# A change to a kernel

A Trainium2 kernel in Tile for eight cores. Each change is traced through the code before it is run; then its result is given, and at the end why.

## The inputs

From the reference program:

~~~python
D_MODEL = 2048
BATCH = 1
SEQ = 256
DEPTH = 2
N_A_LAYERS = DEPTH // 2
N_B_LAYERS = DEPTH - N_A_LAYERS
RMS_EPS = 1e-6
L2_EPS = 1e-6
NEG_INF = -1e30
FORCE_SCORE = 1e4
GDN_QK_HEADS = 16
GDN_V_HEADS = 32
GDN_HEAD_DIM = 128
GDN_QK_DIM = GDN_QK_HEADS * GDN_HEAD_DIM
GDN_V_DIM = GDN_V_HEADS * GDN_HEAD_DIM
GDN_CONV_DIM = 2 * GDN_QK_DIM + GDN_V_DIM
GDN_CONV = 4
GDN_CHUNK = 64
GDN_IN_DIM = GDN_CONV_DIM + GDN_V_DIM + 2 * GDN_V_HEADS
NSA_HEADS = 16
NSA_KV_GROUPS = 4
NSA_HEADS_PER_GROUP = NSA_HEADS // NSA_KV_GROUPS
NSA_HEAD_DIM = 128
NSA_Q_DIM = NSA_HEADS * NSA_HEAD_DIM
NSA_IN_DIM = NSA_Q_DIM + 3 * NSA_HEADS
NSA_KV_DIM = 6 * NSA_KV_GROUPS * NSA_HEAD_DIM
CMP_BLOCK = 32
CMP_STRIDE = 16
CMP_HIDDEN = 256
SEL_BLOCK = 64
SEL_COUNT = 16
WINDOW = 512
Q_BLOCK = 128
SEL_RATIO = SEL_BLOCK // CMP_STRIDE
SEL_OVERLAP_W = (1.0, 2.0, 2.0, 2.0, 1.0)
FFN_HIDDEN = -(-8 * D_MODEL // (3 * 256)) * 256
kernel_name = "yoco_gdn_nsa_hybrid"
~~~

The reference program's inputs, by name, type and shape, before any split over the cores:

~~~text
x: bfloat16 [1, 256, 2048]
mixer_norm_g: bfloat16 [2, 2048]
ffn_norm_g: bfloat16 [2, 2048]
ffn_w_gate_up: bfloat16 [2, 2048, 11264]
ffn_w_down: bfloat16 [2, 5632, 2048]
gdn_w_in: bfloat16 [1, 2048, 12352]
gdn_conv_w: bfloat16 [1, 4, 8192]
gdn_a_log: bfloat16 [1, 32]
gdn_dt_bias: bfloat16 [1, 32]
gdn_out_norm_g: bfloat16 [1, 128]
gdn_w_out: bfloat16 [1, 4096, 2048]
kv_norm_g: bfloat16 [2048]
kv_w: bfloat16 [2048, 3072]
cmp_pos: bfloat16 [32, 128]
cmp_w1_k: bfloat16 [4096, 256]
cmp_w2_k: bfloat16 [256, 128]
cmp_w1_v: bfloat16 [4096, 256]
cmp_w2_v: bfloat16 [256, 128]
nsa_w_in: bfloat16 [1, 2048, 2096]
nsa_w_out: bfloat16 [1, 2048, 2048]
final_norm_g: bfloat16 [2048]
~~~

## The kernel

This version passes the check below. Parts that the changes do not touch are left out, as marked.

~~~python
import math
import ml_dtypes
import numpy as np
import concourse.bass as bass
from concourse import mybir
ACT = mybir.ActivationFunctionType
ALU = mybir.AluOpType
AX = mybir.AxisListType
BF = mybir.dt.bfloat16
F32 = mybir.dt.float32
HF = mybir.dt.float16
EIGHT = ("core_a", "core_b", "hbm")
GROUPS = [list(range(8))]
NEG = -1e30
EPS = 1e-6
KC = 16
# ... lines 17 to 22 left out
def level_masks():
# ... lines 24 to 26 left out
    for lv in range(7):
        b = 1 << lv
        out.append(((j // (2 * b) == i // (2 * b)) & ((j // b) % 2 == 0) & ((i // b) % 2 == 1)).astype(np.float32))
    return np.stack(out, 1)
def kernel(tc, ins, outs):
    nc = tc.nc
    pid = nc.partition_id()
    V, S, G, T = nc.vector, nc.scalar, nc.gpsimd, nc.tensor
# ... lines 35 to 39 left out
    ch_d = nc.inline_tensor(ch_np, name="const_f16")
    cf_np = np.concatenate([ident_np, tri_np, np.ones((128, 128), np.float32)], 1)
    cb_d = nc.inline_tensor(cb_np, name="const_bf")
    cf_d = nc.inline_tensor(cf_np, name="const_f32")
# ... lines 44 to 54 left out
    abf_np = np.concatenate([-cdist.reshape(128, 32), np.where(cval > 0, 0.0, NEG).reshape(128, 32), cval.reshape(128, 32)], 1).astype(np.float32)
    abb_d = nc.inline_tensor(abb_np, name="const_alibi")
    abf_d = nc.inline_tensor(abf_np, name="const_alibi_cmp")
    slope_np = (2.0 ** (-8.0 * np.arange(1, 17) / 16)).astype(np.float32).reshape(1, 16)
    slope_d = nc.inline_tensor(slope_np, name="const_slopes")
    wq = []
    def wdma(out, in_, depth=3):
        d = nc.sync.dma_start(out=out, in_=in_)
        wq.append(d.ins)
        if len(wq) > depth:
            tc.add_manual_dep(
                d.ins, wq[-1 - depth].name,
                mybir.DependencyInfo(mybir.DependencyClass.Sync, mybir.DependencyReason.DATA),
                reason="bounded weight queue",
            )
        return d
    def gather(out_t, in_ap):
        with tc.collective(replica_groups=GROUPS, shared_outs=[out_t[:]], sems=1) as cc:
            (recv,) = cc.sems
            inc = cc.remote_dma_broadcast_einops(out_t[:], in_ap, remote_sem=recv, repeat="R p f -> S p R f")
            cc.wait_inc(recv, inc, acquire=[out_t[:]])
    def mm(out, lhsT, rhs, start, stop):
        return T.matmul(out, lhsT=lhsT, rhs=rhs, start=start, stop=stop)
    w_in = ins["gdn_w_in"][0]
    w_out_g = ins["gdn_w_out"][0]
    gu = ins["ffn_w_gate_up"]
    dn = ins["ffn_w_down"]
    nsa_in = ins["nsa_w_in"][0]
    nsa_out = ins["nsa_w_out"][0]
    kvw = ins["kv_w"]
    x = ins["x"][0]
    from contextlib import ExitStack
    with ExitStack() as es:
        const = es.enter_context(tc.sbuf_pool(name="const", bufs=1))
        arena = es.enter_context(tc.sbuf_pool(name="arena", bufs=1))
        tp = es.enter_context(tc.sbuf_pool(name="tmp", bufs=2))
        pm = es.enter_context(tc.psum_pool(name="pmm", bufs=4))
        pt = es.enter_context(tc.psum_pool(name="ptr", bufs=2))
        ps_ = es.enter_context(tc.psum_pool(name="psm", bufs=2))
        def at_kb(kb, shape, dt, name):
            return arena.tile(shape, dt, name=name, offset=int(kb * 1024))
        FB = (141.5, 153.75)
        HB = (166.0, 170.125)
        def psum_mm(shape):
            t = pm.tile([128, 512], F32, name="mm")
            return t
        def psum_sm():
# ... lines 102 to 116 stand in the diff
        lmask = ch[:, 128:].rearrange("p (l i) -> p l i", l=7)
# ... lines 118 to 155 stand in the diff
        for k in range(0, 32, 8):
            wdma(W_out[:, k:k + 8, :], w_out_g[k * 128:(k + 8) * 128, :].rearrange("(k p) n -> p k n", p=128))
        def load_up(l, part):
            lo, n, kb = ((0, 384, 65.5), (384, 320, 89.5))[part]
            tiles = []
            for half in range(2):
                w = at_kb(kb + half * n / 32, [128, KC, n], BF, f"wgu{l}_{part}_{half}")
                wcols(w, gu[l], n, bass.ds(pid * 704 + (half * 5632 + lo), n))
                tiles.append(w)
            return tiles
        def load_down(l):
            wdn = at_kb(109.5, [128, 8, 6, 256], BF, f"wdn{l}")
            for r in range(8):
                wdma(wdn[:, r, 0:5, :], dn[l, r * 704:r * 704 + 640, :].rearrange("(i p) n -> p i n", p=128))
# ... lines 170 to 288 stand in the diff
                V.scalar_tensor_tensor(nt[:, h, :], pg[:, (h // 2) * 128:(h // 2 + 1) * 128], dd[:, h:h + 1], E[t][:, h, :], op0=ALU.mult, op1=ALU.mult)
            xm = at_kb(89.5 + 7 * t, [128, 7, 4, 128], HF, f"X{t}")
# ... lines 291 to 307 stand in the diff
            trw = psum_tr()
            for h in range(4):
                T.transpose(trw[:, h * 128:(h + 1) * 128], st[:, h, :], identh)
            wt = at_kb(FB[t] + 2, [128, 4, 128], HF, f"wt{t}_0")
# ... lines 312 to 360 stand in the diff
        KV = at_kb(0, [128, KC, 1072], BF, "KV")
        for slot, kind in ((0, 2), (1, 4), (4, 3), (5, 5)):
            for k in (0, 8):
                wdma(KV[:, k:k + 8, slot * 128:(slot + 1) * 128],
                     kvw[k * 128:(k + 8) * 128, bass.ds(g_idx * 128 + kind * 512, 128)].rearrange("(k p) n -> p k n", p=128))
        for k in (0, 8):
            wdma(KV[:, k:k + 8, 768:1024], nsa_in[k * 128:(k + 8) * 128, bass.ds(pid * 256, 256)].rearrange("(k p) n -> p k n", p=128))
        wdma(KV[:, :, 1024:1072], nsa_in[:, 2048:2096].rearrange("(k p) n -> p k n", p=128))
        for slot, kind in ((2, 0), (3, 1)):
            for k in (0, 8):
                wdma(KV[:, k:k + 8, slot * 128:(slot + 1) * 128],
                     kvw[k * 128:(k + 8) * 128, bass.ds(g_idx * 128 + kind * 512, 128)].rearrange("(k p) n -> p k n", p=128))
        posr = const.tile([32, 128], BF, name="posr")
        G.dma_start(out=posr[:], in_=ins["cmp_pos"][:, :])
        slp = const.tile([128, 2], F32, name="slp")
        wdma(slp[:], slope_d[0:1, bass.ds(pid * 2, 2)].broadcast_to([128, 2]))
# ... lines 377 to 453 stand in the diff
        def finish(t, p, gains, tag):
            nk = len(gains)
            F = nk * 256 + 2
            V.tensor_tensor(h_res[t][:], p, h_res[t][:], op=ALU.add)
            pay = tp.tile([128, F], BF, name=f"pay_{tag}_{t}", tag=f"pay{nk}_{t}", bufs=1)
            sq = tp.tile([128, 2, 128], BF, name="hsq", bufs=1)
            S.activation(sq[:], h_res[t][:], ACT.Square)
            for i, g0 in enumerate(gains):
                V.tensor_tensor(pay[:, i * 256:(i + 1) * 256].rearrange("p (j i) -> p j i", j=2), h_res[t][:],
                                gT[:, g0:g0 + 2].unsqueeze(2).broadcast_to([128, 2, 128]), op=ALU.mult)
            pq = psum_sm()
            for j in range(2):
                mm(pq[:, 0:1], sq[:, j, :], ones_b[:, 0:1], j == 0, j == 1)
            split(pay, F, pq[:, 0:1])
            hg = at_kb(HB[t] if nk == 1 else FB[t], [128, 8, F], BF, f"hg_{tag}_{t}")
            gather(hg, pay[:])
            return hg, nk
        def rstd_of(t, hg, nk):
            F = nk * 256 + 2
            r = tp.tile([128, 4], F32, name=f"rst{t}")
            V.reduce_sum(r[:, 0:1], hg[:, :, F - 2:F], axis=AX.XY)
            V.tensor_scalar(r[:, 1:2], r[:, 0:1], 1.0 / 2048, EPS, op0=ALU.mult, op1=ALU.add)
            G.tensor_tensor(r[:, 2:3], r[:, 1:2], mhalf[:, 0:1], op=ALU.pow)
            return r
        def chunk(hg, k, i=0):
            r, j = k // 2, k % 2
            return hg[:, r, i * 256 + j * 128:i * 256 + j * 128 + 128]
        def colmat(p, wtile, src):
            for j in range(2):
                n = len(src)
                for q, (wsl, rhs) in enumerate(src):
                    mm(p[:, j * 128:(j + 1) * 128], wtile(wsl, j), rhs, q == 0, q == n - 1)
        hg0 = []
        for t in range(2):
            p = psum_mm(None)
            colmat(p, lambda k, j: W_out[:, k, j * 128:(j + 1) * 128],
                   [(k, ogat[t][:, k // 4, (k % 4) * 128:(k % 4 + 1) * 128]) for k in range(32)])
            hg0.append(finish(t, p[:, 0:256].rearrange("p (j i) -> p j i", j=2), [16], "h0"))
        def ffn_up(t, hgn, wups, tag):
            hg, nk = hgn
            r = rstd_of(t, hg, nk)
            hs = tp.tile([128, 6, 128], HF, name=f"hs{t}", bufs=1)
            for (lo, n), (wg_, wu_) in zip(((0, 384), (384, 320)), wups):
                pg = psum_mm(None)
                pu = psum_mm(None)
                for k in range(KC):
                    mm(pg[:, 0:n], chunk(hg, k), wg_[:, k, :], k == 0, k == KC - 1)
                for k in range(KC):
                    mm(pu[:, 0:n], chunk(hg, k), wu_[:, k, :], k == 0, k == KC - 1)
                sg = tp.tile([128, 384], HF, name="sg")
                S.activation(sg[:, 0:n], pg[:, 0:n], ACT.Silu, scale=r[:, 2:3])
                hd = tp.tile([128, 384], HF, name="hd")
                V.scalar_tensor_tensor(hd[:, 0:n], pu[:, 0:n], r[:, 2:3], sg[:, 0:n], op0=ALU.mult, op1=ALU.mult)
                tr = psum_tr()
                for c in range(0, n, 128):
                    w = min(128, n - c)
                    T.transpose(tr[0:w, c:c + 128], hd[:, c:c + w], identh)
                full = n // 128
                i0 = lo // 128
                V.tensor_copy(hs[:, i0:i0 + full, :], tr[:, 0:full * 128].rearrange("p (c i) -> p c i", c=full))
                if n % 128:
                    V.memset(hs[64:128, 5, :], 0.0)
                    V.tensor_copy(hs[0:64, 5, :], tr[0:64, full * 128:full * 128 + 128])
            gt = at_kb(FB[t], [128, 8, 768], HF, f"hid_{tag}_{t}")
            gather(gt, hs[:].rearrange("p c i -> p (c i)"))
            return gt
        def hid_src(gt):
            src = []
            for r in range(8):
                for i in range(6):
                    np_ = 128 if i < 5 else 64
                    src.append(((r, i, np_), gt[0:np_, r, i * 128:(i + 1) * 128]))
            return src
        W1 = [at_kb(33.5, [128, 32, 256], BF, "w1k"), at_kb(49.5, [128, 32, 256], BF, "w1v")]
        for i, nm in enumerate(("cmp_w1_k", "cmp_w1_v")):
            for k in range(0, 32, 8):
                wdma(W1[i][:, k:k + 8, :], ins[nm][k * 128:(k + 8) * 128, :].rearrange("(r d) h -> d r h", d=128))
        W2 = const.tile([128, 2, 2, 128], BF, name="w2")
        for i, nm in enumerate(("cmp_w2_k", "cmp_w2_v")):
            wdma(W2[:, i, :, :], ins[nm].rearrange("(t p) d -> p t d", p=128))
        gts = [ffn_up(t, hg0[t], (up0a, up0b), "f0") for t in range(2)]
        abb = at_kb(107.5, [128, 512], BF, "abb")
        wdma(abb[:], abb_d[:, :])
        abf = at_kb(108.5, [128, 96], F32, "abf")
        wdma(abf[:], abf_d[:, :])
        up1a = load_up(1, 0)
        hg1 = []
        for t in range(2):
            p = psum_mm(None)
            colmat(p, lambda s, j: dn0[0:s[2], s[0], s[1], j * 128:(j + 1) * 128], hid_src(gts[t]))
            hg1.append(finish(t, p[:, 0:256].rearrange("p (j i) -> p j i", j=2), [18, 20], "h1"))
        dn1 = load_down(1)
        bias = at_kb(94.5, [128, 2, 256], F32, "abias")
        cbias = at_kb(109.0, [128, 2, 2, 16], F32, "cbias")
        for h in range(2):
            V.scalar_tensor_tensor(bias[:, h, :], abb[:, 0:256], slp[:, h:h + 1], abb[:, 256:512], op0=ALU.mult, op1=ALU.add)
            V.scalar_tensor_tensor(cbias[:, :, h, :], abf[:, 0:32].rearrange("p (t n) -> p t n", t=2), slp[:, h:h + 1],
                                   abf[:, 32:64].rearrange("p (t n) -> p t n", t=2), op0=ALU.mult, op1=ALU.add)
        trp = psum_tr(BF)
        T.transpose(trp[:, 0:32], posr[:, :], ident[0:32, 0:32])
        posT = const.tile([128, 32], BF, name="posT")
# ... lines 555 to 558 left out
        hidT = const.tile([128, 2, 2, 16], HF, name="hidT")
        kcm = const.tile([128, 16], HF, name="kcm")
        agat = []
        for t in range(2):
            hg, nk = hg1[t]
            sl = slice(t * 128, (t + 1) * 128)
            r = rstd_of(t, hg, nk)
            V.tensor_scalar(r[:, 3:4], r[:, 2:3], 128.0 ** -0.5, None, op0=ALU.mult)
            dgr = tp.tile([128, 128], F32, name="dgr", bufs=1)
            V.tensor_scalar(dgr[:], identf, r[:, 2:3], None, op0=ALU.mult)
            prb = psum_sm()
            mm(prb[:, 0:128], onesf, dgr[:], True, True)
            rb = tp.tile([128, 128], F32, name="rb", bufs=1)
            V.tensor_copy(rb[:], prb[:, 0:128])
            pk = psum_mm(None)
            for c in range(4):
                for k in range(KC):
                    mm(pk[:, c * 128:(c + 1) * 128], KV[:, k, c * 128:(c + 1) * 128], chunk(hg, k, 1), k == 0, k == KC - 1)
            V.tensor_tensor(kT[:, :, sl], pk[:].rearrange("p (c i) -> p c i", c=4), rb[:].unsqueeze(1).broadcast_to([128, 4, 128]), op=ALU.mult)
            pv = psum_mm(None)
# ... lines 579 to 581 left out
            pq = psum_mm(None)
# ... lines 583 to 715 left out
~~~

## The check

Each version is built for the chip and then run in the instruction-level simulator with its race detector on. The run must end, and the outputs must be finite and agree with the reference within bounds. A version can fail by a data race, a semaphore race, a deadlock, NaN or inf, wrong values, a read of memory that it has not written, or a refusal by the build. The simulator fills memory that was never written with NaN and refuses most reads of bytes that still belong to an earlier tile. Tile gives a tile its slot at its first write; tiles of one tag take their slots in the order in which the code first writes them, while other ready work may be reordered; a deadlock over slots is found when the kernel is built.

## Change 1, to the kernel above

~~~diff
--- before.py
+++ after.py
@@ -102,15 +102,16 @@
             return ps_.tile([128, 512], F32, name="sm")
         def psum_tr(dt=HF):
             return pt.tile([128, 1024], dt, name="tr")
+        def psum_trf():
+            return pt.tile([128, 512], F32, name="trf", tag="tr")
         cb = const.tile([128, 2 * 128], BF, name="cb")
         ch = const.tile([128, 8 * 128], HF, name="ch")
         cf = const.tile([128, 3 * 128], F32, name="cf")
         x_t = [at_kb(109.5 + 4 * t, [128, 2048], BF, f"x{t}") for t in range(2)]
-        nc.scalar.dma_start(out=cb[:], in_=cb_d[:, :])
-        nc.scalar.dma_start(out=ch[:], in_=ch_d[:, :])
         for t in range(2):
             for hf in range(2):
                 wdma(x_t[t][:, hf * 1024:(hf + 1) * 1024], x[t * 128:(t + 1) * 128, hf * 1024:(hf + 1) * 1024], depth=8)
+        nc.scalar.dma_start(out=cb[:], in_=cb_d[:, :])
         ident = cb[:, 0:128]
         negm = cb[:, 128:256]
         identh = ch[:, 0:128]
@@ -118,38 +119,39 @@
         identf = cf[:, 0:128]
         trif = cf[:, 128:256]
         onesf = cf[:, 256:384]
+        cw = ins["gdn_conv_w"][0]
+        own2 = lambda v: v[bass.ds(pid * 256, 256)].rearrange("(r p) -> r p", p=128)
+        grow = const.tile([16, 128], BF, name="grow")
+        G.dma_start(out=grow[:], in_=ins["mixer_norm_g"][0].rearrange("(r p) -> r p", p=128))
+        crow = const.tile([32, 128], BF, name="crow")
+        for p0, nh, base in ((0, 2, 0), (8, 2, 2048), (16, 4, 4096)):
+            for h in range(nh):
+                G.dma_start(out=crow[p0 + 4 * h:p0 + 4 * h + 4, :], in_=cw[:, bass.ds(pid * (128 * nh) + (base + h * 128), 128)])
+        adt = const.tile([128, 2, 4], BF, name="adt")
+        nc.scalar.dma_start(out=adt[:, 0, :], in_=ins["gdn_a_log"][0:1, bass.ds(pid * 4, 4)].broadcast_to([128, 4]))
+        nc.scalar.dma_start(out=adt[:, 1, :], in_=ins["gdn_dt_bias"][0:1, bass.ds(pid * 4, 4)].broadcast_to([128, 4]))
         ones_b = const.tile([128, 128], BF, name="ones_b")
-        G.memset(ones_b[:], 1.0)
+        V.memset(ones_b[:], 1.0)
         mhalf = const.tile([128, 8], F32, name="mhalf")
         V.memset(mhalf[:, 0:4], -0.5)
         V.memset(mhalf[:, 4:8], 0.5)
-        grow = const.tile([24, 128], BF, name="grow")
-        nc.scalar.dma_start(out=grow[0:16, :], in_=ins["mixer_norm_g"][0].rearrange("(r p) -> r p", p=128))
-        crow = const.tile([32, 128], BF, name="crow")
-        cw = ins["gdn_conv_w"][0]
-        own2 = lambda v: v[bass.ds(pid * 256, 256)].rearrange("(r p) -> r p", p=128)
-        for tl, base in ((0, 0), (1, 2048)):
-            for h in range(2):
-                nc.scalar.dma_start(out=crow[tl * 8 + h * 4:tl * 8 + h * 4 + 4, :], in_=cw[:, bass.ds(pid * 256 + (base + h * 128), 128)])
-        for h in range(4):
-            G.dma_start(out=crow[16 + h * 4:20 + h * 4, :], in_=cw[:, bass.ds(pid * 512 + (4096 + h * 128), 128)])
-        G.dma_start(out=cf[:], in_=cf_d[:, :])
-        wba = at_kb(107.5, [128, KC, 64], BF, "wba")
-        wdma(wba[:], w_in[:, 12288:12352].rearrange("(k p) n -> p k n", p=128))
-        for r0, v in ((16, ins["ffn_norm_g"][0]), (18, ins["mixer_norm_g"][1]), (20, ins["kv_norm_g"]), (22, ins["ffn_norm_g"][1])):
-            G.dma_start(out=grow[r0:r0 + 2, :], in_=own2(v))
-        adt = const.tile([128, 8], BF, name="adt")
-        G.dma_start(out=adt[:, 0:4], in_=ins["gdn_a_log"][0:1, bass.ds(pid * 4, 4)].broadcast_to([128, 4]))
-        G.dma_start(out=adt[:, 4:8], in_=ins["gdn_dt_bias"][0:1, bass.ds(pid * 4, 4)].broadcast_to([128, 4]))
-        og = const.tile([128, 128], BF, name="og")
-        G.dma_start(out=og[:], in_=ins["gdn_out_norm_g"][0:1, :].broadcast_to([128, 128]))
         def wcols(out, src, n, col, step=4):
             for k in range(0, KC, step):
                 wdma(out[:, k:k + step, :], src[k * 128:(k + step) * 128, col].rearrange("(k p) n -> p k n", p=128))
         S1 = at_kb(0, [128, KC, 1536], BF, "S1")
-        for lo, n, col in ((256, 256, bass.ds(pid * 256 + 2048, 256)), (0, 256, bass.ds(pid * 256, 256)),
-                           (512, 512, bass.ds(pid * 512 + 4096, 512)), (1024, 512, bass.ds(pid * 512 + 8192, 512))):
+        wba = at_kb(107.5, [128, KC, 64], BF, "wba")
+        wcols(S1[:, :, 256:512], w_in, 256, bass.ds(pid * 256 + 2048, 256))
+        wdma(wba[:], w_in[:, 12288:12352].rearrange("(k p) n -> p k n", p=128))
+        G.dma_start(out=cf[:], in_=cf_d[:, :])
+        G.dma_start(out=ch[:], in_=ch_d[:, :])
+        wcols(S1[:, :, 0:256], w_in, 256, bass.ds(pid * 256, 256))
+        for lo, n, col in ((512, 512, bass.ds(pid * 512 + 4096, 512)), (1024, 512, bass.ds(pid * 512 + 8192, 512))):
             wcols(S1[:, :, lo:lo + n], w_in, n, col)
+        og = const.tile([128, 128], BF, name="og")
+        G.dma_start(out=og[:], in_=ins["gdn_out_norm_g"][0:1, :].broadcast_to([128, 128]))
+        grow2 = const.tile([8, 128], BF, name="grow2")
+        for r0, v in ((0, ins["ffn_norm_g"][0]), (2, ins["mixer_norm_g"][1]), (4, ins["kv_norm_g"]), (6, ins["ffn_norm_g"][1])):
+            G.dma_start(out=grow2[r0:r0 + 2, :], in_=own2(v))
         xsh = at_kb(177.25, [128, 2, 256], BF, "xsh")
         wdma(xsh[:], x[:, bass.ds(pid * 256, 256)].rearrange("(t p) n -> p t n", p=128))
         W_out = at_kb(49.5, [128, 32, 256], BF, "W_out")
@@ -170,119 +172,189 @@
             wdma(wdn[0:64, :, 5, :], dn[l].rearrange("(r q) n -> q r n", r=8)[640:704])
             return wdn
         up0a = load_up(0, 0)
-        gps = psum_tr(BF)
-        T.transpose(gps[:, 0:24], grow[:, :], ident[0:24, 0:24])
-        T.transpose(gps[:, 32:64], crow[:, :], ident[0:32, 0:32])
+        b2 = lambda a: a.unsqueeze(2).broadcast_to([128, 2, 2])
+        v22 = lambda a: a.rearrange("p (a b) -> p a b", a=2)
+        xnT = [at_kb(125.5 + 4 * t, [128, KC, 128], HF, f"xnT{t}") for t in range(2)]
         gT = const.tile([128, 64], F32, name="gT")
-        V.tensor_copy(gT[:, 0:24], gps[:, 0:24])
-        V.tensor_copy(gT[:, 32:64], gps[:, 32:64])
         dg = at_kb(133.5, [128, 32, 128], BF, "dg")
-        for q in range(4):
-            eng = V if q < 2 else G
-            eng.tensor_tensor(
-                dg[:, q * 8:q * 8 + 8, :], ident.unsqueeze(1).broadcast_to([128, 8, 128]),
-                gT[:, 32 + q * 8:40 + q * 8].unsqueeze(2).broadcast_to([128, 8, 128]), op=ALU.mult)
-        xnT = [at_kb(125.5 + 4 * t, [128, KC, 128], HF, f"xnT{t}") for t in range(2)]
-        for t in range(2):
-            xn = at_kb(117.5 + 4 * t, [128, 2048], HF, f"xn{t}")
-            ssx = tp.tile([128, 2], F32, name="ssx")
-            S.activation(xn[:], x_t[t][:], ACT.Square, accum_out=ssx[:, 0:1])
-            V.tensor_scalar(ssx[:, 1:2], ssx[:, 0:1], 1.0 / 2048, EPS, op0=ALU.mult, op1=ALU.add)
-            rx = tp.tile([128, 1], F32, name="rx")
-            G.tensor_tensor(rx[:], ssx[:, 1:2], mhalf[:, 0:1], op=ALU.pow)
-            V.tensor_scalar(xn[:], x_t[t][:], rx[:], None, op0=ALU.mult)
-            for q in range(2):
-                tr = psum_tr()
-                for k in range(8):
-                    T.transpose(tr[:, k * 128:(k + 1) * 128], xn[:, (q * 8 + k) * 128:(q * 8 + k + 1) * 128], identh)
-                V.tensor_tensor(
-                    xnT[t][:, q * 8:q * 8 + 8, :], tr[:].rearrange("p (k i) -> p k i", k=8),
-                    gT[:, q * 8:q * 8 + 8].unsqueeze(2).broadcast_to([128, 8, 128]), op=ALU.mult)
-        nega = const.tile([128, 4], F32, name="nega")
-        S.activation(nega[:], adt[:, 0:4], ACT.Exp)
-        beta, gc, eg, kd, E = [], [], [], [], []
-        for t in range(2):
-            pb = psum_sm()
-            for k in range(KC):
-                mm(pb[:, 0:64], xnT[t][:, k, :], wba[:, k, :], k == 0, k == KC - 1)
-            sp = tp.tile([128, 8], F32, name="sp")
-            V.tensor_scalar(sp[:, 0:4], pb[:, bass.ds(pid * 4, 4)], -1.0, None, op0=ALU.mult)
-            V.tensor_tensor(sp[:, 4:8], pb[:, bass.ds(pid * 4 + 32, 4)], adt[:, 4:8], op=ALU.add)
-            ab = tp.tile([128, 8], F32, name="ab")
-            S.activation(ab[:], sp[:], ACT.Abs)
-            S.activation(ab[:], ab[:], ACT.Exp, scale=-1.0)
-            S.activation(ab[:], ab[:], ACT.Ln, bias=1.0)
-            spl = tp.tile([128, 8], F32, name="spl")
-            V.scalar_tensor_tensor(spl[:], sp[:], 0.0, ab[:], op0=ALU.max, op1=ALU.add)
-            be = const.tile([128, 4], F32, name=f"beta{t}")
-            S.activation(be[:], spl[:, 0:4], ACT.Exp, scale=-1.0)
-            gg = tp.tile([128, 4], F32, name="gg")
-            V.scalar_tensor_tensor(gg[:], spl[:, 4:8], -1.0, nega[:], op0=ALU.mult, op1=ALU.mult)
-            gb = at_kb(113.5 + 2 * t, [128, 4, 128], F32, f"gb{t}")
-            V.tensor_copy(gb[:], gg[:].unsqueeze(2).broadcast_to([128, 4, 128]))
-            pg = psum_sm()
-            mm(pg[:, 0:4], trif, gg[:], True, True)
-            mm(pg[:, 4:8], onesf, gg[:], True, True)
-            gct = const.tile([128, 16], F32, name=f"gc{t}")
-            V.tensor_copy(gct[:, 0:8], pg[:, 0:8])
-            V.tensor_scalar(gct[:, 8:12], gct[:, 0:4], -1.0, None, op0=ALU.mult)
-            V.tensor_tensor(gct[:, 12:16], gct[:, 4:8], gct[:, 0:4], op=ALU.subtract)
-            egt = const.tile([128, 8], F32, name=f"eg{t}")
-            S.activation(egt[:, 0:4], gct[:, 0:4], ACT.Exp)
-            S.activation(egt[:, 4:8], gct[:, 12:16], ACT.Exp)
-            pr = psum_sm()
-            for h in range(4):
-                mm(pr[:, h * 128:(h + 1) * 128], gb[:, h, :], trif, True, False)
-                mm(pr[:, h * 128:(h + 1) * 128], ident, negm, False, True)
-            Et = at_kb(103.5 + t, [128, 4, 128], HF, f"E{t}")
-            for h in range(4):
-                S.activation(Et[:, h, :], pr[:, h * 128:(h + 1) * 128], ACT.Exp, bias=gct[:, 8 + h:9 + h])
-            beta.append(be)
-            gc.append(gct)
-            eg.append(egt)
-            E.append(Et)
         pre = at_kb(FB[0] + 8, [128, 8, 259], HF, "pre")
         V.memset(pre[:, :, 0:3], 0.0)
         kqT = at_kb(174.25, [128, 4, 256], HF, "kqT")
         ktok = at_kb(176.25, [128, 2, 2, 128], HF, "ktok")
-        NT, AT, rr, DD = [], [], [], []
-        Wt, Wn, Xm = [], [], []
+        es_pe = ExitStack()
+        es_pe.enter_context(tc.manual_schedule(engines={mybir.EngineType.PE}))
+        gps = psum_tr(BF)
+        T.transpose(gps[:, 0:16], grow[:, :], ident[0:16, 0:16])
+        T.transpose(gps[:, 32:64], crow[:, :], ident[0:32, 0:32])
+        V.tensor_copy(gT[:, 0:16], gps[:, 0:16])
+        V.tensor_copy(gT[:, 32:64], gps[:, 32:64])
+        for t in range(2):
+            junk = at_kb(117.5 + 4 * t, [128, 2048], HF, f"xjunk{t}")
+            ssx = tp.tile([128, 4], F32, name="ssx")
+            S.activation(junk[:, 0:1024], x_t[t][:, 0:1024], ACT.Square, accum_out=ssx[:, 0:1])
+            V.scalar_tensor_tensor(junk[:, 1024:2048], x_t[t][:, 1024:2048], 1.0, x_t[t][:, 1024:2048], op0=ALU.mult, op1=ALU.mult, accum_out=ssx[:, 1:2])
+            V.tensor_tensor(ssx[:, 2:3], ssx[:, 0:1], ssx[:, 1:2], op=ALU.add)
+            V.tensor_scalar(ssx[:, 3:4], ssx[:, 2:3], 1.0 / 2048, EPS, op0=ALU.mult, op1=ALU.add)
+            rx = tp.tile([128, 1], F32, name="rx")
+            G.tensor_tensor(rx[:], ssx[:, 3:4], mhalf[:, 0:1], op=ALU.pow)
+            dx = tp.tile([128, 128], HF, name="dx")
+            V.tensor_scalar(dx[:], ident, rx[:], None, op0=ALU.mult)
+            for q in range(4):
+                px = psum_mm(None)
+                for k in range(4):
+                    c = q * 4 + k
+                    mm(px[:, k * 128:(k + 1) * 128], x_t[t][:, c * 128:(c + 1) * 128], dx[:], True, True)
+                if q % 2 == 0:
+                    V.tensor_tensor(
+                        xnT[t][:, q * 4:q * 4 + 4, :], px[:].rearrange("p (k i) -> p k i", k=4),
+                        gT[:, q * 4:q * 4 + 4].unsqueeze(2).broadcast_to([128, 4, 128]), op=ALU.mult)
+                else:
+                    for k in range(4):
+                        c = q * 4 + k
+                        S.activation(xnT[t][:, c, :], px[:, k * 128:(k + 1) * 128], ACT.Copy, scale=gT[:, c:c + 1])
+        for q in range(4):
+            G.tensor_tensor(
+                dg[:, q * 8:q * 8 + 8, :], ident.unsqueeze(1).broadcast_to([128, 8, 128]),
+                gT[:, 32 + q * 8:40 + q * 8].unsqueeze(2).broadcast_to([128, 8, 128]), op=ALU.mult)
         def project(t, c0, n):
             p = psum_mm(None)
             for c in range(n):
                 for k in range(KC):
                     mm(p[:, c * 128:(c + 1) * 128], S1[:, k, (c0 + c) * 128:(c0 + c + 1) * 128], xnT[t][:, k, :], k == 0, k == KC - 1)
             S.copy(pre[:, c0:c0 + n, 3 + t * 128:131 + t * 128], p[:, 0:n * 128].rearrange("p (c i) -> p c i", c=n))
-        for t in range(2):
-            project(t, 2, 2)
-            project(t, 0, 2)
+        nega = const.tile([128, 4], F32, name="nega")
+        S.activation(nega[:], adt[:, 0, :], ACT.Exp)
+        project(0, 2, 2)
+        pb = psum_sm()
+        for t in range(2):
+            for k in range(KC):
+                mm(pb[:, t * 64:t * 64 + 64], xnT[t][:, k, :], wba[:, k, :], k == 0, k == KC - 1)
+        pbv = pb[:, 0:128].rearrange("p (t n) -> p t n", t=2)
+        sp = tp.tile([128, 2, 2, 4], F32, name="sp", bufs=1)
+        V.tensor_scalar(sp[:, 0], pbv[:, :, bass.ds(pid * 4, 4)], -1.0, None, op0=ALU.mult)
+        V.tensor_tensor(sp[:, 1], pbv[:, :, bass.ds(pid * 4 + 32, 4)], adt[:, 1, :].unsqueeze(1).broadcast_to([128, 2, 4]), op=ALU.add)
+        ab = tp.tile([128, 2, 2, 4], F32, name="ab", bufs=1)
+        V.scalar_tensor_tensor(ab[:], sp[:], -1.0, sp[:], op0=ALU.mult, op1=ALU.max)
+        S.activation(ab[:], ab[:], ACT.Exp, scale=-1.0)
+        S.activation(ab[:], ab[:], ACT.Ln, bias=1.0)
+        spl = tp.tile([128, 2, 2, 4], F32, name="spl", bufs=1)
+        V.scalar_tensor_tensor(spl[:], sp[:], 0.0, ab[:], op0=ALU.max, op1=ALU.add)
+        be = const.tile([128, 2, 4], F32, name="beta")
+        S.activation(be[:], spl[:, 0], ACT.Exp, scale=-1.0)
+        gg = tp.tile([128, 2, 4], F32, name="gg", bufs=1)
+        V.scalar_tensor_tensor(gg[:], spl[:, 1], -1.0, nega[:].unsqueeze(1).broadcast_to([128, 2, 4]), op0=ALU.mult, op1=ALU.mult)
+        gb = at_kb(113.5, [128, 8, 128], F32, "gb")
+        ggf = gg[:].rearrange("p t h -> p (t h)")
+        V.tensor_copy(gb[:], ggf.unsqueeze(2).broadcast_to([128, 8, 128]))
+        project(1, 2, 2)
+        pg = psum_sm()
+        mm(pg[:, 0:8], trif, ggf, True, True)
+        mm(pg[:, 8:16], onesf, ggf, True, True)
+        gct = const.tile([128, 24], F32, name="gc")
+        V.tensor_copy(gct[:, 0:8], pg[:, 0:8])
+        V.tensor_scalar(gct[:, 16:24], pg[:, 0:8], -1.0, None, op0=ALU.mult)
+        V.tensor_tensor(gct[:, 8:16], pg[:, 8:16], gct[:, 0:8], op=ALU.subtract)
+        egt = const.tile([128, 2, 2, 4], F32, name="eg")
+        S.activation(egt[:].rearrange("p a t h -> p (a t h)"), gct[:, 0:16], ACT.Exp)
+        project(0, 0, 2)
+        E = []
+        for t in range(2):
+            pr = psum_sm()
+            for h in range(4):
+                mm(pr[:, h * 128:(h + 1) * 128], gb[:, t * 4 + h, :], trif, True, False)
+                mm(pr[:, h * 128:(h + 1) * 128], ident, negm, False, True)
+            Et = at_kb(103.5 + t, [128, 4, 128], HF, f"E{t}")
+            for h in range(4):
+                S.activation(Et[:, h, :], pr[:, h * 128:(h + 1) * 128], ACT.Exp, bias=gct[:, 16 + t * 4 + h:17 + t * 4 + h])
+            E.append(Et)
+            if t == 0:
+                project(1, 0, 2)
+        pe = psum_sm()
+        for h in range(4):
+            mm(pe[:, h * 128:(h + 1) * 128], gb[:, 4 + h, :], trif, True, True)
+        erow = at_kb(FB[1] + 6, [128, 4, 128], HF, "erow")
+        S.activation(erow[:], pe[:].rearrange("p (h i) -> p h i", h=4), ACT.Exp)
+        vs, zs, vv = [None, None], [None, None], [None, None]
+        cst = const.tile([128, 2, 8], F32, name="cst")
+        rr, DD = [None, None], [None, None]
+        def v_piece(t, st):
+            def f(i):
+                if i == 0:
+                    st["p"] = psum_sm()
+                p = st["p"]
+                for m in range(i * 8, i * 8 + 8):
+                    c, k = m // KC, m % KC
+                    mm(p[:, c * 128:(c + 1) * 128], S1[:, k, (4 + c) * 128:(5 + c) * 128], xnT[t][:, k, :], k == 0, k == KC - 1)
+                if i == 7:
+                    S.copy(pre[:, 4:8, 3 + t * 128:131 + t * 128], p[:].rearrange("p (c i) -> p c i", c=4))
+            return f
+        def cv_piece(t, st):
+            def f(i):
+                if i == 0:
+                    st["p"] = psum_sm()
+                pv = st["p"]
+                for h in (2 * i, 2 * i + 1):
+                    for j in range(4):
+                        mm(pv[:, h * 128:(h + 1) * 128], pre[:, 4 + h, j + t * 128:j + t * 128 + 128], dg[:, 16 + h * 4 + j, :], j == 0, j == 3)
+                if i == 1:
+                    vt = at_kb(FB[1] + 10 + t, [128, 4, 128], HF, f"vs{t}")
+                    v_ = at_kb(109.5 + t, [128, 4, 128], HF, f"vv{t}")
+                    S.activation(v_[:], pv[:].rearrange("p (h i) -> p h i", h=4), ACT.Silu)
+                    for a in range(2):
+                        V.tensor_scalar(vt[:, 2 * a:2 * a + 2, :], v_[:, 2 * a:2 * a + 2, :], rr[t][:, 8 + a:9 + a], None, op0=ALU.mult)
+                    vs[t] = vt
+            return f
+        def z_piece(t, st):
+            def f(i):
+                if i == 0:
+                    st["p"] = psum_sm()
+                pz = st["p"]
+                for k in (2 * i, 2 * i + 1):
+                    mm(pz[:], xnT[t][:, k, :], S1[:, k, 1024:1536], k == 0, k == KC - 1)
+                if i == 7:
+                    zz = at_kb(111.5 + t, [128, 4, 128], HF, f"zz{t}")
+                    S.activation(zz[:], pz[:].rearrange("p (h i) -> p h i", h=4), ACT.Silu)
+                    zt = at_kb(HB[t] + 2, [128, 4, 128], HF, f"zs{t}")
+                    G.tensor_tensor(zt[:], zz[:], og[:].unsqueeze(1).broadcast_to([128, 4, 128]), op=ALU.mult)
+                    zs[t] = zt
+            return f
+        pieces = []
+        for mk, n in ((v_piece, 8), (cv_piece, 2), (z_piece, 8)):
+            for t in range(2):
+                f = mk(t, {})
+                pieces += [(f, i) for i in range(n)]
+        pieces.reverse()
+        def fill(n=1):
+            for _ in range(n):
+                if pieces:
+                    f, i = pieces.pop()
+                    f(i)
+        NT, AT, Xm, sqs = [], [], [], []
+        for t in range(2):
             pc = psum_mm(None)
-            for c in range(4):
+            for c in (2, 3, 0, 1):
                 for j in range(4):
                     mm(pc[:, c * 128:(c + 1) * 128], dg[:, c * 4 + j, :], pre[:, c, j + t * 128:j + t * 128 + 128], j == 0, j == 3)
             S.activation(kqT[:, :, t * 128:(t + 1) * 128], pc[:].rearrange("p (c i) -> p c i", c=4), ACT.Silu)
+            sq = at_kb(117.5 + t, [128, 4, 128], BF, f"sq{t}")
+            V.tensor_tensor(sq[:], kqT[:, :, t * 128:(t + 1) * 128], kqT[:, :, t * 128:(t + 1) * 128], op=ALU.mult)
+            sqs.append(sq)
+        for t in range(2):
             sl = slice(t * 128, (t + 1) * 128)
-            sq = tp.tile([128, 4, 128], BF, name="sq", bufs=1)
-            S.activation(sq[:], kqT[:, :, sl], ACT.Square)
-            pss = psum_sm()
+            fill(2)
+            pss = psum_trf()
             for c in range(4):
-                mm(pss[:, c:c + 1], sq[:, c, :], ones_b[:, 0:1], True, True)
-            r_ = const.tile([128, 16], F32, name=f"r{t}")
-            V.tensor_scalar(r_[:, 0:4], pss[:, 0:4], EPS, None, op0=ALU.add)
-            G.tensor_tensor(r_[:, 4:8], r_[:, 0:4], mhalf[:, 0:4], op=ALU.pow)
-            G.tensor_tensor(r_[:, 8:10], r_[:, 2:4], mhalf[:, 4:6], op=ALU.pow)
-            V.reciprocal(r_[:, 10:12], r_[:, 2:4])
-            dd = const.tile([128, 16], F32, name=f"d{t}")
-            b2 = lambda a: a.unsqueeze(2).broadcast_to([128, 2, 2])
-            v22 = lambda a: a.rearrange("p (a b) -> p a b", a=2)
-            V.tensor_tensor(v22(dd[:, 0:4]), v22(beta[t][:]), b2(r_[:, 10:12]), op=ALU.mult)
-            V.tensor_tensor(v22(dd[:, 4:8]), v22(beta[t][:]), b2(r_[:, 6:8]), op=ALU.mult)
-            V.tensor_tensor(v22(dd[:, 8:12]), v22(eg[t][:, 4:8]), b2(r_[:, 6:8]), op=ALU.mult)
-            V.tensor_scalar(dd[:, 12:16], eg[t][:, 0:4], -1.0, None, op0=ALU.mult)
+                mm(pss[:, c:c + 1], sqs[t][:, c, :], ones_b[:, 0:1], True, True)
             pg = psum_mm(None)
             for a in range(2):
                 mm(pg[:, a * 128:(a + 1) * 128], kqT[:, 2 + a, sl], kqT[:, 2 + a, sl], True, True)
                 mm(pg[:, (2 + a) * 128:(3 + a) * 128], kqT[:, 2 + a, sl], kqT[:, a, sl], True, True)
+            r_ = const.tile([128, 16], F32, name=f"r{t}")
+            V.tensor_scalar(r_[:, 0:4], pss[:, 0:4], EPS, None, op0=ALU.add)
+            G.tensor_tensor(r_[:, 4:8], r_[:, 0:4], mhalf[:, 0:4], op=ALU.pow)
+            V.tensor_tensor(r_[:, 10:12], r_[:, 6:8], r_[:, 6:8], op=ALU.mult)
+            dd = const.tile([128, 16], F32, name=f"d{t}")
+            V.tensor_tensor(v22(dd[:, 0:4]), v22(be[:, t]), b2(r_[:, 10:12]), op=ALU.mult)
             nt = at_kb(105.5 + t, [128, 4, 128], HF, f"NT{t}")
             at = at_kb(HB[t], [128, 4, 128], HF, f"AT{t}")
             for h in range(4):
@@ -291,17 +363,33 @@
             for lv in range(7):
                 eng = V if lv < 2 else G
                 eng.tensor_tensor(xm[:, lv], nt[:], lmask[:, lv, :].unsqueeze(1).broadcast_to([128, 4, 128]), op=ALU.mult)
+            V.tensor_tensor(r_[:, 8:10], r_[:, 2:4], r_[:, 6:8], op=ALU.mult)
+            V.tensor_tensor(v22(dd[:, 4:8]), v22(be[:, t]), b2(r_[:, 6:8]), op=ALU.mult)
+            V.tensor_tensor(v22(dd[:, 8:12]), v22(egt[:, 1, t]), b2(r_[:, 6:8]), op=ALU.mult)
             for h in range(4):
                 V.scalar_tensor_tensor(at[:, h, :], pg[:, (2 + h // 2) * 128:(3 + h // 2) * 128], r_[:, 6 + h // 2:7 + h // 2], E[t][:, h, :], op0=ALU.mult, op1=ALU.mult)
+            V.tensor_scalar(v22(cst[:, t, 0:4]), b2(r_[:, 4:6]), 128.0 ** -0.5, None, op0=ALU.mult)
+            V.scalar_tensor_tensor(cst[:, t, 4:8], cst[:, t, 0:4], 1.0 / 128, cst[:, t, 0:4], op0=ALU.mult, op1=ALU.mult)
             trk = psum_tr()
             for a in range(2):
                 T.transpose(trk[:, a * 128:(a + 1) * 128], kqT[:, 2 + a, sl], identh)
-            V.tensor_copy(ktok[:, t], trk[:, 0:256].rearrange("p (a i) -> p a i", a=2))
+            S.copy(ktok[:, t], trk[:, 0:256].rearrange("p (a i) -> p a i", a=2))
+            fill(2)
             NT.append(nt)
             AT.append(at)
-            rr.append(r_)
-            DD.append(dd)
+            rr[t] = r_
+            DD[t] = dd
             Xm.append(xm)
+        ke = at_kb(FB[1] + 8, [128, 4, 128], HF, "ke")
+        qe = at_kb(FB[1] + 9, [128, 4, 128], HF, "qe")
+        for a in range(2):
+            G.tensor_tensor(qe[:, 2 * a:2 * a + 2, :], kqT[:, a, 128:256].unsqueeze(1).broadcast_to([128, 2, 128]), erow[:, 2 * a:2 * a + 2, :], op=ALU.mult)
+            V.scalar_tensor_tensor(ke[:, 2 * a:2 * a + 2, :], kqT[:, 2 + a, 128:256].unsqueeze(1).broadcast_to([128, 2, 128]), -1.0,
+                                   erow[:, 2 * a:2 * a + 2, :], op0=ALU.mult, op1=ALU.mult)
+        kde = at_kb(178.25, [128, 4, 128], HF, "kde")
+        for h in range(4):
+            G.tensor_scalar(kde[:, h, :], ktok[:, 0, h // 2, :], DD[0][:, 8 + h:9 + h], None, op0=ALU.mult)
+        Wt, Wn = [], []
         for t in range(2):
             st = at_kb(FB[t], [128, 4, 128], HF, f"st{t}_0")
             V.tensor_tensor(st[:], identh.unsqueeze(1).broadcast_to([128, 4, 128]), Xm[t][:, 0], op=ALU.subtract)
@@ -312,49 +400,104 @@
             S.copy(wt[:], trw[:, 0:512].rearrange("p (h i) -> p h i", h=4))
             Wt.append(st)
             Wn.append(wt)
+            fill(1)
         for lv in range(1, 7):
+            pbs = []
             for t in range(2):
                 p1 = psum_mm(None)
                 for h in range(4):
                     mm(p1[:, h * 128:(h + 1) * 128], Xm[t][:, lv, h, :], Wn[t][:, h, :], True, True)
                 pb_ = at_kb(FB[t] + 4 + lv % 2, [128, 4, 128], HF, f"P{t}_{lv}")
                 S.copy(pb_[:], p1[:].rearrange("p (h i) -> p h i", h=4))
-                p2 = psum_mm(None)
-                for h in range(4):
-                    mm(p2[:, h * 128:(h + 1) * 128], pb_[:, h, :], Wt[t][:, h, :], True, True)
+                pbs.append(pb_)
+                fill(1)
+            for t in range(2):
+                pb_ = pbs[t]
                 if lv < 6:
                     p3 = psum_mm(None)
                     for h in range(4):
                         mm(p3[:, h * 128:(h + 1) * 128], Wt[t][:, h, :], pb_[:, h, :], True, True)
                     wt = at_kb(FB[t] + 2 + lv % 2, [128, 4, 128], HF, f"wt{t}_{lv}")
                     V.tensor_tensor(wt[:], Wn[t][:], p3[:].rearrange("p (h i) -> p h i", h=4), op=ALU.subtract)
+                p2 = psum_mm(None)
+                for h in range(4):
+                    mm(p2[:, h * 128:(h + 1) * 128], pb_[:, h, :], Wt[t][:, h, :], True, True)
                 st = at_kb(FB[t] + lv % 2, [128, 4, 128], HF, f"st{t}_{lv}")
                 V.tensor_tensor(st[:], Wt[t][:], p2[:].rearrange("p (h i) -> p h i", h=4), op=ALU.subtract)
                 Wt[t] = st
                 if lv < 6:
                     Wn[t] = wt
-        vs, zs = [], []
-        for t in range(2):
-            project(t, 4, 4)
-            pv = psum_mm(None)
-            for h in range(4):
-                for j in range(4):
-                    mm(pv[:, h * 128:(h + 1) * 128], pre[:, 4 + h, j + t * 128:j + t * 128 + 128], dg[:, 16 + h * 4 + j, :], j == 0, j == 3)
-            vv = at_kb(109.5 + t, [128, 4, 128], HF, f"vv{t}")
-            S.activation(vv[:], pv[:].rearrange("p (h i) -> p h i", h=4), ACT.Silu)
-            vt = at_kb(FB[1] + 10 + t, [128, 4, 128], HF, f"vs{t}")
-            for a in range(2):
-                V.tensor_scalar(vt[:, 2 * a:2 * a + 2, :], vv[:, 2 * a:2 * a + 2, :], rr[t][:, 8 + a:9 + a], None, op0=ALU.mult)
-            vs.append(vt)
-        for t in range(2):
-            pz = psum_mm(None)
-            for k in range(KC):
-                mm(pz[:], xnT[t][:, k, :], S1[:, k, 1024:1536], k == 0, k == KC - 1)
-            zz = at_kb(111.5 + t, [128, 4, 128], HF, f"zz{t}")
-            S.activation(zz[:], pz[:].rearrange("p (h i) -> p h i", h=4), ACT.Silu)
-            zt = at_kb(HB[t] + 2, [128, 4, 128], HF, f"zs{t}")
-            V.tensor_tensor(zt[:], zz[:], og[:].unsqueeze(1).broadcast_to([128, 4, 128]), op=ALU.mult)
-            zs.append(zt)
+                fill(1)
+        h_res = [const.tile([128, 2, 128], F32, name=f"hres{t}") for t in range(2)]
+        gps = psum_tr(BF)
+        T.transpose(gps[:, 512:520], grow2[:, :], ident[0:8, 0:8])
+        V.tensor_copy(gT[:, 16:24], gps[:, 512:520])
+        for t in range(2):
+            for j in range(2):
+                T.transpose(gps[:, (2 * t + j) * 128:(2 * t + j + 1) * 128], xsh[:, t, j * 128:(j + 1) * 128], ident)
+            S.copy(h_res[t][:], gps[:, t * 256:t * 256 + 256].rearrange("p (j i) -> p j i", j=2))
+        ogat = []
+        def o_norm(t, po):
+            f = tp.tile([128, 16], F32, name="fo")
+            osq = tp.tile([128, 4, 128], BF, name="osq", bufs=1)
+            for h in range(4):
+                S.activation(osq[:, h, :], po[:, h * 128:(h + 1) * 128], ACT.Square, accum_out=f[:, h:h + 1])
+            V.tensor_tensor(f[:, 4:8], f[:, 0:4], cst[:, t, 4:8], op=ALU.mult)
+            V.tensor_scalar(f[:, 4:8], f[:, 4:8], EPS, None, op0=ALU.add)
+            G.tensor_tensor(f[:, 8:12], f[:, 4:8], mhalf[:, 0:4], op=ALU.pow)
+            V.tensor_tensor(f[:, 12:16], f[:, 8:12], cst[:, t, 0:4], op=ALU.mult)
+            on = tp.tile([128, 4, 128], HF, name="on", bufs=1)
+            for h in range(4):
+                V.scalar_tensor_tensor(on[:, h, :], po[:, h * 128:(h + 1) * 128], f[:, 12 + h:13 + h], zs[t][:, h, :], op0=ALU.mult, op1=ALU.mult)
+            return on
+        def o_send(t, on):
+            tro = psum_tr()
+            for h in range(4):
+                T.transpose(tro[:, h * 128:(h + 1) * 128], on[:, h, :], identh)
+            osend = at_kb(HB[t] + 3, [128, 512], HF, f"osend{t}")
+            S.copy(osend[:], tro[:, 0:512])
+            og_t = at_kb(FB[t], [128, 8, 512], HF, f"ogat{t}")
+            gather(og_t, osend[:])
+            ogat.append(og_t)
+        def v_new(t, rin):
+            pw = psum_mm(None)
+            for h in range(4):
+                mm(pw[:, h * 128:(h + 1) * 128], Wt[t][:, h, :], rin[:, h, :], True, True)
+            vn = at_kb(HB[t] + 1, [128, 4, 128], HF, f"vn{t}")
+            for h in range(4):
+                if h % 2 == 0:
+                    V.tensor_scalar(vn[:, h, :], pw[:, h * 128:(h + 1) * 128], DD[t][:, 4 + h:5 + h], None, op0=ALU.mult)
+                else:
+                    S.activation(vn[:, h, :], pw[:, h * 128:(h + 1) * 128], ACT.Copy, scale=DD[t][:, 4 + h:5 + h])
+            return vn
+        vn = v_new(0, vs[0])
+        fill(2)
+        pS = psum_mm(None)
+        for h in range(4):
+            mm(pS[:, h * 128:(h + 1) * 128], kde[:, h, :], vn[:, h, :], True, True)
+        S1st = at_kb(177.25, [128, 4, 128], HF, "S1st")
+        V.tensor_copy(S1st[:], pS[:].rearrange("p (h i) -> p h i", h=4))
+        po0 = psum_mm(None)
+        for h in range(4):
+            mm(po0[:, h * 128:(h + 1) * 128], AT[0][:, h, :], vn[:, h, :], True, True)
+        fill(2)
+        py = psum_mm(None)
+        for h in range(4):
+            mm(py[:, h * 128:(h + 1) * 128], ke[:, h, :], S1st[:, h, :], True, True)
+        rin = at_kb(179.25, [128, 4, 128], HF, "rin")
+        V.tensor_tensor(rin[:], py[:].rearrange("p (h i) -> p h i", h=4), vs[1][:], op=ALU.add)
+        on0 = o_norm(0, po0)
+        fill(2)
+        vn1 = v_new(1, rin)
+        fill(100)
+        po1 = psum_mm(None)
+        for h in range(4):
+            mm(po1[:, h * 128:(h + 1) * 128], qe[:, h, :], S1st[:, h, :], True, False)
+            mm(po1[:, h * 128:(h + 1) * 128], AT[1][:, h, :], vn1[:, h, :], False, True)
+        o_send(0, on0)
+        on1 = o_norm(1, po1)
+        o_send(1, on1)
+        es_pe.close()
         up0b = load_up(0, 1)
         dn0 = load_down(0)
         g_idx = pid // 2
@@ -377,77 +520,6 @@
         NW = at_kb(133.5, [128, KC, 256], BF, "NW")
         for k in (0, 8):
             wdma(NW[:, k:k + 8, :], nsa_out[k * 128:(k + 8) * 128, :].rearrange("(k p) n -> p k n", p=128))
-        h_res = [const.tile([128, 2, 128], F32, name=f"hres{t}") for t in range(2)]
-        for t in range(2):
-            trx = psum_tr(BF)
-            for j in range(2):
-                T.transpose(trx[:, j * 128:(j + 1) * 128], xsh[:, t, j * 128:(j + 1) * 128], ident)
-            V.tensor_copy(h_res[t][:], trx[:, 0:256].rearrange("p (j i) -> p j i", j=2))
-        S1st = None
-        ogat = []
-        for t in range(2):
-            if t == 0:
-                rin = vs[0]
-            else:
-                py = psum_mm(None)
-                pq = psum_mm(None)
-                for h in range(4):
-                    mm(py[:, h * 128:(h + 1) * 128], kqT[:, 2 + h // 2, 128:256], S1st[:, h, :], True, True)
-                for h in range(4):
-                    mm(pq[:, h * 128:(h + 1) * 128], kqT[:, h // 2, 128:256], S1st[:, h, :], True, True)
-                rin = at_kb(179.25, [128, 4, 128], HF, "rin")
-                for h in range(4):
-                    V.scalar_tensor_tensor(rin[:, h, :], py[:, h * 128:(h + 1) * 128], DD[1][:, 12 + h:13 + h], vs[1][:, h, :], op0=ALU.mult, op1=ALU.add)
-                qs = at_kb(FB[1] + 8, [128, 4, 128], F32, "qs")
-                for h in range(4):
-                    S.activation(qs[:, h, :], pq[:, h * 128:(h + 1) * 128], ACT.Copy, scale=eg[1][:, h:h + 1])
-            pw = psum_mm(None)
-            for h in range(4):
-                mm(pw[:, h * 128:(h + 1) * 128], Wt[t][:, h, :], rin[:, h, :], True, True)
-            vn = at_kb(HB[t] + 1, [128, 4, 128], HF, f"vn{t}")
-            for h in range(4):
-                if h % 2 == 0:
-                    V.tensor_scalar(vn[:, h, :], pw[:, h * 128:(h + 1) * 128], DD[t][:, 4 + h:5 + h], None, op0=ALU.mult)
-                else:
-                    S.activation(vn[:, h, :], pw[:, h * 128:(h + 1) * 128], ACT.Copy, scale=DD[t][:, 4 + h:5 + h])
-            if t == 0:
-                kde = at_kb(178.25, [128, 4, 128], HF, "kde")
-                for h in range(4):
-                    V.tensor_scalar(kde[:, h, :], ktok[:, 0, h // 2, :], DD[0][:, 8 + h:9 + h], None, op0=ALU.mult)
-                pS = psum_mm(None)
-                for h in range(4):
-                    mm(pS[:, h * 128:(h + 1) * 128], kde[:, h, :], vn[:, h, :], True, True)
-                S1st = at_kb(177.25, [128, 4, 128], HF, "S1st")
-                V.tensor_copy(S1st[:], pS[:].rearrange("p (h i) -> p h i", h=4))
-            po = psum_mm(None)
-            for h in range(4):
-                mm(po[:, h * 128:(h + 1) * 128], AT[t][:, h, :], vn[:, h, :], True, True)
-            ot = at_kb(FB[t] + 6, [128, 4, 128], F32, f"ot{t}")
-            if t == 0:
-                V.tensor_copy(ot[:], po[:].rearrange("p (h i) -> p h i", h=4))
-            else:
-                V.tensor_tensor(ot[:], po[:].rearrange("p (h i) -> p h i", h=4), qs[:], op=ALU.add)
-            f = tp.tile([128, 24], F32, name="fo")
-            osq = tp.tile([128, 4, 128], BF, name="osq", bufs=1)
-            S.activation(osq[:], ot[:], ACT.Square)
-            V.reduce_sum(f[:, 0:4], osq[:], axis=AX.X)
-            V.tensor_scalar(v22(f[:, 4:8]), b2(rr[t][:, 4:6]), 128.0 ** -0.5, None, op0=ALU.mult)
-            V.tensor_tensor(f[:, 8:12], f[:, 4:8], f[:, 4:8], op=ALU.mult)
-            V.scalar_tensor_tensor(f[:, 12:16], f[:, 0:4], 1.0 / 128, f[:, 8:12], op0=ALU.mult, op1=ALU.mult)
-            V.tensor_scalar(f[:, 12:16], f[:, 12:16], EPS, None, op0=ALU.add)
-            G.tensor_tensor(f[:, 16:20], f[:, 12:16], mhalf[:, 0:4], op=ALU.pow)
-            V.tensor_tensor(f[:, 20:24], f[:, 16:20], f[:, 4:8], op=ALU.mult)
-            on = tp.tile([128, 4, 128], HF, name="on", bufs=1)
-            for h in range(4):
-                V.scalar_tensor_tensor(on[:, h, :], ot[:, h, :], f[:, 20 + h:21 + h], zs[t][:, h, :], op0=ALU.mult, op1=ALU.mult)
-            tro = psum_tr()
-            for h in range(4):
-                T.transpose(tro[:, h * 128:(h + 1) * 128], on[:, h, :], identh)
-            osend = at_kb(HB[t] + 3, [128, 512], HF, f"osend{t}")
-            S.copy(osend[:], tro[:, 0:512])
-            og_t = at_kb(FB[t], [128, 8, 512], HF, f"ogat{t}")
-            gather(og_t, osend[:])
-            ogat.append(og_t)
         def split(pay, F, ss):
             V.tensor_copy(pay[:, F - 2:F - 1], ss)
             V.tensor_tensor(pay[:, F - 1:F], ss, pay[:, F - 2:F - 1], op=ALU.subtract)
~~~

### Trace

1. Hunks, in diff order.
   - Constants: `psum_trf` is a float32 2 KiB tile on tag `tr`; `cb` and `ch` loads move queue and order.
   - Loads: `grow` shrinks to 16 rows and `grow2` holds 8 more; `crow` becomes one loop; `adt` becomes [128,2,4]; S1 and `wba` loads are reordered.
   - Norm: row-normalise then transpose becomes a matmul of `x_t` against `dx`, inside `tc.manual_schedule` for PE.
   - Gates: both token tiles share `pb`, `pg`, `gct`, `egt`, `gb`; `erow` is new.
   - `v_piece`, `cv_piece` and `z_piece` are queued and emitted by `fill`, on tag `sm`.
   - Solve: split into two t loops, p3 before p2.
   - Output: `ke`, `qe`, `kde`, `o_norm`, `o_send`, `v_new`; `h_res` moves up. The old tail block is removed.

2. Loads. For `crow`, (0,2,0) writes rows 0–7, (8,2,2048) rows 8–15 and (16,4,4096) rows 16–31. The column is `pid * (128 * nh)`, so 256·pid for q and k and 512·pid for v, equal to the removed expressions. All 32 rows are filled before `T.transpose(gps[:, 32:64], crow...)`. `grow` fills 16 rows and is transposed with a 16×16 identity. `grow2` rows 0,2,4,6 go to `gT[:, 16:24]`, so gains 16, 18, 20 and 22 keep their meaning. `cw` and `own2` are defined before use, as are `b2` and `v22`.

3. Norm. `mm(px, x_t[...], dx)` gives out[c, i] = Σ x[p,c]·ident[p,i]·rx, which is x[i,c]·rx[i]: the transposed normalised tile. A bfloat16 stationary operand meets a float16 moving one; `project` in the passing code mixes S1 (BF) and `xnT` (HF) equally. Each of four matmuls is a complete group on its own 128 columns, so clearing the bank's bits loses nothing. q = 0 and 2 leave through V; q = 1 and 3 through ACT with `scale=gT[:, c:c + 1]`. All 16 chunks of `xnT` are written.
   The sum of squares is split: ACT accumulates columns 0–1023, and V's `scalar_tensor_tensor` accumulates 1024–2047 into float32 `ssx[:, 1:2]`. Does that accumulator add? The Trainium skill mentions accumulator outputs but does not state the reduction of this instruction. The intended reading is a sum; this remains a residual doubt.

4. Gates. `pb` takes 16 matmuls into columns 0–63, then 16 into 64–127. The second start clears the bits only after the first group is complete, and data remain, so no partial sum is hit. `sp[:, 0]` and `sp[:, 1]` are each [128,2,4], matching `pbv`. `ab` = max(−sp, sp) is the absolute value; `spl` is softplus; `be` = exp(−softplus(−b)) is the sigmoid.
   `gct` holds cumulative g in 0–7, total minus cumulative in 8–15, and the negative in 16–23. `egt` flattens 16 values as (a,t,h), so `egt[:, 1, t]` is exp(total−gc). The bias index 16+4t+h picks the right negative. Each V instruction reading `pg` has one PSUM operand.

5. `erow`: `gb[:, 4 + h, :]` broadcasts g of tile 1, so `pe[i, j]` is gc[j] in every row. `qe` is q·exp(gc) along tokens and `ke` is −k·exp(gc). Head h maps to a = h//2 through slices 2a:2a+2. Thus `py` equals the removed −eg·(k·S), and `po1` accumulates q·exp(gc)·S plus AT·vn in one group per head, start True then False. Nothing on PE separates the pair inside the bank, since the h loop closes each group before the next starts.

6. Do the pieces arrive before their readers? There are 2·8 + 2·2 + 2·8 = 36. The pss loop takes 2+2 per t: 8 in total, all `v_piece(0)`. The first solve loop takes 2, reaching 10. Each of six levels takes 2+2: after level 1, 14; level 2, 18; level 6, 34. `fill(2)` after `v_new(0, vs[0])` takes 35 and 36.
   Pieces 9–16 are v for t=1, 17–20 are cv and 21–36 are z. Piece 18, in level 2, reads `rr[0]`, set in the pss loop. `vs[0]` is set at 18 and `vs[1]` at 20, before their uses. `zs[0]` is set at 28, before `o_norm(0, po0)`; `zs[1]` at 36, before `o_norm(1, po1)`. The v writes cover `pre` 3–130 and 131–258; cv reads 0–130 and 128–258, with 0–2 from the memset.

7. PSUM slots under fixed PE order. Could a slot wait on later PE work? On tag `sm` (2): pb, pg, pr0, pr1, pe, v0, v1, cv0, and so on; only one piece accumulator is open at a time, because the list is consumed sequentially. Reuse waits on the tile two earlier, whose ACT or V readers depend on earlier PE work.
   On `tr` (2): gps, pss0, trk0, pss1, trk1, trw0, trw1, gps again, tro0, tro1; each is evacuated from already issued work. On `mm` (4): a middle level takes p1(0), p1(1), p3(0), p2(0), then p3(1) reuses p1(0), already copied. At the end pw, pS, po0 and py fill four; pw1 reuses pw, read by `vn`; po1 reuses pS, read by S1st. `po0` keeps its own slot until `o_norm(0)`. No cycle appears.
   The second `gps` mixes V and S reads with later transposes in one bank; Tile serialises same-bank pairs of two engines.

8. Arena, in KiB. `gb` 113.5–117.5 succeeds `x1`, last read by the px matmuls. `sq` 117.5–119.5 succeeds `xjunk0`. `vv` and `zz` 109.5–113.5 succeed `x0`. `pre` is 149.5 to about 153.55, below 153.75. `erow` is 159.75–160.75, above P (to 159.75); `ke` 161.75, `qe` 162.75, `vs` 163.75–165.75, below AT at 166. `kde` 178.25 is next to xsh's end. S1st at 177.25 replaces `xsh`, whose transposes into `h_res` come earlier in code. `ogat1` 153.75–161.75 covers st, wt, P and `erow`; their last readers (the solve's levels, `v_new(1)`, `ke`, `qe`) need no gathered data.
   `tmp` loses a 1 KiB `sq` and gains 512 bytes of `dx`; const grows by little beyond `grow2` and `cst`, with per-tile tiles removed.

9. Scales. r_ 6:8 is k's inverse norm; its square replaces the reciprocal, and r_ 2:4 times 6:8 replaces the square root. `cst` 4:8 is c²/128, so `o_norm` reproduces the old expression. `on` has one buffer: `o_send(0, on0)` precedes `o_norm(1, po1)`, and its PE transposes stand after po1, which does not need on1. GpSimd work added (`dg`, `zt`, `qe`, `kde`) touches SBUF only, obeying the Trainium skill's PSUM page that GpSimd cannot reach PSUM. Later use of the removed `beta`, `eg` or `gc` does not appear in the printed lines; lines 583 to 715 are left out.

10. Forecast. No fault has been found. The riskiest new access is the read of `zs`, `vs` and `rr` through the deferred pieces; the fill count closes it, with piece 36 emitted by the `fill(2)` after `v_new(0, vs[0])`. The remaining doubts are the V accumulator's reduction and builder handling of the manual PE order. A pass is expected.

Verdict before the run: it passes the check (chance of passing: 81 in 100).

### Result

The version passed the check.

## Why change 1 passed

A near version deadlocked:

~~~text
concourse.bass_interp.DeadlockException: Deadlock detected!
Tile S1st_1149 (needed by I-1150, InstTensorCopy from kernel.py::471) is waiting for a slot of tag 'offset=181504 bytes=1024 bufs=1 align_bytes=32' of pool 'arena' (bufs=1); all of that tag's slots are held by xsh_176.
Tile w1v_1453 (needed by I-1458, InstDMACopy from kernel.py::62) is waiting for a slot of tag 'offset=50688 bytes=16384 bufs=1 align_bytes=32' of pool 'arena' (bufs=1); all of that tag's slots are held by W_out_178.
If the tiles on a line above must be live at the same time, raise bufs= for their tag or give some of them another tag.
[cut]
~~~

From that version to this one:

~~~diff
--- before.py
+++ after.py
@@ -429,4 +429,12 @@
                     Wn[t] = wt
                 fill(1)
+        h_res = [const.tile([128, 2, 128], F32, name=f"hres{t}") for t in range(2)]
+        gps = psum_tr(BF)
+        T.transpose(gps[:, 512:520], grow2[:, :], ident[0:8, 0:8])
+        V.tensor_copy(gT[:, 16:24], gps[:, 512:520])
+        for t in range(2):
+            for j in range(2):
+                T.transpose(gps[:, (2 * t + j) * 128:(2 * t + j + 1) * 128], xsh[:, t, j * 128:(j + 1) * 128], ident)
+            S.copy(h_res[t][:], gps[:, t * 256:t * 256 + 256].rearrange("p (j i) -> p j i", j=2))
         ogat = []
         def o_norm(t, po):
@@ -489,12 +497,4 @@
         o_send(0, on0)
         on1 = o_norm(1, po1)
-        h_res = [const.tile([128, 2, 128], F32, name=f"hres{t}") for t in range(2)]
-        gps = psum_tr(BF)
-        T.transpose(gps[:, 512:520], grow2[:, :], ident[0:8, 0:8])
-        V.tensor_copy(gT[:, 16:24], gps[:, 512:520])
-        for t in range(2):
-            for j in range(2):
-                T.transpose(gps[:, (2 * t + j) * 128:(2 * t + j + 1) * 128], xsh[:, t, j * 128:(j + 1) * 128], ident)
-            S.copy(h_res[t][:], gps[:, t * 256:t * 256 + 256].rearrange("p (j i) -> p j i", j=2))
         o_send(1, on1)
         es_pe.close()
~~~

The tightest place is arena reuse under the fixed PE order. `tc.manual_schedule(engines={mybir.EngineType.PE})` keeps PE in code order, and `S1st = at_kb(177.25, ...)` takes the slot that `xsh` holds (offset 181504, which is 177.25 KiB). `xsh` is released only after its last reads, the transposes `T.transpose(gps[...], xsh[:, t, j * 128:(j + 1) * 128], ident)`. Here these stand before `ogat = []`, so before pw, pS and everything that reads `S1st`; the PE reaches them without needing `S1st`, and the slot comes free.

In the near version the same lines stood after `on1 = o_norm(1, po1)`. The py and po1 matmuls, earlier in PE order, read `S1st`; its first write, `V.tensor_copy(S1st[:], ...)`, waited for `xsh`, and `xsh` waited for transposes queued behind py. The message names the slot wait: `S1st_1149` waits for the slot held by `xsh_176`; the rest of the cycle is read from the code. Its second line, `w1v_1453` waiting for `W_out_178`, likely follows: `W_out` is freed only by output matmuls that come after the stuck work.

The rule, PE code order plus slot release at the last reader, is read from the code and agrees with the message. The build found the cycle, so the near version gave no program.

On a chip. No chip run of this version is shown, and a pass in the simulator leaves that open.

The trace in hindsight. The forecast was right, and step 8 decided it: "S1st at 177.25 replaces `xsh`, whose transposes into `h_res` come earlier in code" is exactly the order that the near version broke. Step 7 claimed no cycle for PSUM tags only, and step 10 ranked the deferred pieces as riskiest, not this slot.

Step 6's fills recount: 8, 10, 34, 36. Step 6's "`vs[0]` is set at 18 and `vs[1]` at 20" is right, and "Piece 18, in level 2, reads `rr[0]`" holds too, since level 2 emits 15 to 18. One detail is false: step 1 says that the `cb` and `ch` loads "move queue and order", but `cb` stays on `nc.scalar` and changes only its order, while `ch` moves to `G`. Nothing later in the trace rests on it.

The pass settles, for the simulator, the doubts about the V accumulator's sum and the builder's handling of manual PE order. Step 9 rested on left-out lines for later uses of removed names.

To carry over. When a change fixes one engine's order to code order, check for each arena offset reused inside that region that the old tile's last reader on that engine stands before the first instruction there that needs the new tile.
